# A change to a kernel

A Trainium2 kernel in Tile for eight cores. Each change is traced through the code before it is run; then its result is given, and at the end why.

## The inputs

From the reference program:

~~~python
D_MODEL = 2048
BATCH = 1
SEQ = 256
DEPTH = 1
A_HEADS = 8
A_HEAD_DIM = 128
A_WIDTH = A_HEADS * A_HEAD_DIM
MOBA_BLOCK = 256
MOBA_TOPK = 3
MOBA_Q_CHUNK = 16
REL_BUCKETS = 32
REL_MAX_EXACT = 16
REL_MAX_DIST = 128
B_HEADS = 8
B_KEY_DIM = 128
B_VAL_DIM = 128
B_FWIDTH = B_HEADS * B_KEY_DIM
B_IWIDTH = B_HEADS * B_VAL_DIM
HGRN_CHUNK = 64
D_FF = ((8 * D_MODEL // 3 + 255) // 256) * 256
PLE_DIM = 256
NORM_EPS = 1e-6
IN_SIZES = (A_WIDTH, A_WIDTH, A_WIDTH, B_FWIDTH, B_FWIDTH, B_IWIDTH, B_IWIDTH, D_MODEL, D_MODEL)
IN_WIDTH = sum(IN_SIZES)
kernel_name = "hybrid_moba_hgrn2_gated_block"
_first_inputs = setup_float32
_narrow_inputs = setup_float32
~~~

The reference program's inputs, by name, type and shape, before any split over the cores:

~~~text
x: bfloat16 [1, 256, 2048]
p: bfloat16 [1, 1, 256, 256]
norm_mix: bfloat16 [1, 2048]
w_in: bfloat16 [1, 2048, 11264]
hgrn_norm: bfloat16 [1, 1024]
w_proj_a: bfloat16 [1, 1024, 2048]
w_proj_b: bfloat16 [1, 1024, 2048]
w_out: bfloat16 [1, 2048, 2048]
norm_ffn: bfloat16 [1, 2048]
w_gate_up: bfloat16 [1, 2048, 11264]
w_down: bfloat16 [1, 5632, 2048]
w_ple: bfloat16 [1, 256, 2048]
w_ple_gate: bfloat16 [1, 2048, 2048]
rel_bias: bfloat16 [32, 8]
hgrn_lb_logits: bfloat16 [2, 1024]
norm_final: bfloat16 [2048]
~~~

## The kernel

This version passes the check below.

~~~python
import math
from contextlib import ExitStack
import ml_dtypes
import numpy as np
from concourse import bass, mybir
ALL = ("core_a", "core_b", "hbm")
F32, BF = mybir.dt.float32, mybir.dt.bfloat16
AF, OP = mybir.ActivationFunctionType, mybir.AluOpType
NEG = -1.0e30
EPS = 1e-6
D, S, KT = 2048, 256, 16
FF, FS = 5632, 704
GROUPS = [list(range(8))]
def input_shard_spec():
    return {
        "norm_ffn": (None, ALL),
        "hgrn_norm": (None, ALL),
        "hgrn_lb_logits": (None, ALL),
        "rel_bias": (None, ALL),
        "norm_final": (ALL,),
        "w_proj_a": (None, None, ALL),
        "w_proj_b": (None, None, ALL),
        "w_out": (None, None, ALL),
        "w_down": (None, None, ALL),
        "w_ple": (None, None, ALL),
        "w_ple_gate": (None, None, ALL),
    }
def _bucket_onehot():
    table = np.zeros((33, 384), np.float32)
    for j in range(384):
        n = 255 - j
        if n < 0:
            table[32, j] = 1.0
            continue
        if n < 16:
            b = n
        else:
            b = 16 + int(np.float32(np.log(np.float32(n) / np.float32(16))) / np.float32(math.log(8.0)) * np.float32(16))
            b = min(b, 31)
        table[b, j] = 1.0
    return table
def kernel(tc, ins, outs):
    nc = tc.nc
    out = outs[0]
    V, A, P, T, G = nc.vector, nc.scalar, nc.gpsimd, nc.tensor, nc.sync
    pid = G.partition_id()
    pid_p, pid_a, pid_v = P.partition_id(), A.partition_id(), V.partition_id()
    ET = mybir.EngineType
    c_ident = nc.inline_tensor(np.eye(128).astype(ml_dtypes.bfloat16), name="c_ident")
    c_mask = nc.inline_tensor(np.triu(np.ones((128, 128))).astype(ml_dtypes.bfloat16), name="c_mask")
    c_oh = nc.inline_tensor(_bucket_onehot().astype(ml_dtypes.bfloat16), name="c_oh")
    skew = nc.dram_tensor("skew", [128 * 384], BF)
    with ExitStack() as es:
        cst = es.enter_context(tc.sbuf_pool(name="cst", bufs=1))
        wp = es.enter_context(tc.sbuf_pool(name="wp", bufs=1))
        ex = es.enter_context(tc.sbuf_pool(name="ex", bufs=1))
        wk = es.enter_context(tc.sbuf_pool(name="wk", bufs=1))
        ps = es.enter_context(tc.psum_pool(name="ps", bufs=1))
        ya_all = ex.tile([128, 8, 256], BF, name="ya_all")
        yb_all = ex.tile([128, 8, 256], BF, name="yb_all")
        mx_all = [ex.tile([128, 8, 256], BF, name=f"mx_all{h}") for h in range(2)]
        h2_t = ex.tile([128, 2, 8, 258], BF, name="h2_t")
        h2_all = [h2_t[:, h] for h in range(2)]
        a01_all = [ex.tile([128, 8, 256], BF, name=f"a01_all{h}") for h in range(2)]
        act_all = {i: ex.tile([128, 8, 256], BF, name=f"act_all{i}") for i in (2, 3, 4)}
        hg_all, hg_src = a01_all[0], act_all[4]
        rem_all = ex.tile([64, 8, 256], BF, name="rem_all")
        x2_all, fin_all = mx_all, h2_all
        def acc(name):
            return ps.tile([128, 512], F32, name=name, tag="acc", bufs=4)
        def aux(name, shape, dt=F32):
            return ps.tile(shape, dt, name=name, tag="aux", bufs=4)
        def t1(name):
            return wk.tile([128, 256], F32, name=name, tag="t1", bufs=11)
        def w8(name):
            return wp.tile([128, 16, 256], BF, name=name, tag="w8", bufs=6)
        es.enter_context(tc.manual_schedule(engines={ET.PE, ET.Activation, ET.SP, ET.Pool, ET.DVE}))
        st0 = cst.tile([16, 128], BF, name="st0")
        A.dma_start(out=st0[:], in_=ins["norm_mix"][0, :].rearrange("(k p) -> k p", p=128))
        ident = cst.tile([128, 128], BF, name="ident")
        A.dma_start(out=ident[:], in_=c_ident[:, :])
        x_sb = wp.tile([128, 2, 2048], BF, name="x_sb", tag="w8", bufs=6)
        def load_x(h):
            G.dma_start(out=x_sb[:, :, 1024 * h:1024 * h + 1024], in_=ins["x"][0, :, 1024 * h:1024 * h + 1024].rearrange("(t p) c -> p t c", p=128))
        A.preload_act_table_set("silu_and_others")
        st = cst.tile([5, 128], BF, name="st")
        A.dma_start(out=st[0:2, :], in_=ins["norm_ffn"][0, :].rearrange("(k p) -> k p", p=128))
        A.dma_start(out=st[2:3, :], in_=ins["hgrn_norm"][:, :])
        A.dma_start(out=st[3:5, :], in_=ins["hgrn_lb_logits"][:, :])
        oh = cst.tile([33, 384], BF, name="oh")
        A.dma_start(out=oh[:], in_=c_oh[:, :])
        rb = cst.tile([32, 1], BF, name="rb")
        A.dma_start(out=rb[:], in_=ins["rel_bias"][:, :])
        mask = cst.tile([128, 128], BF, name="mask")
        A.dma_start(out=mask[:], in_=c_mask[:, :])
        loads = []
        DEP = mybir.DependencyInfo(mybir.DependencyClass.Sync, mybir.DependencyReason.DATA)
        def raw(i):
            return i.ins if hasattr(i, "ins") else i
        def load(dst, src, after=None, lim=2):
            i = raw(G.dma_start(out=dst, in_=src))
            if len(loads) >= lim:
                tc.add_manual_dep(i, loads[-lim].name, DEP)
            if after is not None:
                tc.add_manual_dep(i, raw(after).name, DEP)
            loads.append(i)
        def load_k(dst, src, parts=2, after=None, lim=2):
            n = dst.shape[1] // parts
            for j in range(parts):
                load(dst[:, n * j:n * j + n, :], src[128 * n * j:128 * n * (j + 1), :].rearrange("(k p) c -> p k c", p=128), after=after, lim=lim)
        w_in = ins["w_in"]
        whg = [w8(f"w_hg{i}") for i in range(2)]
        def load_hg(i, j):
            load(whg[i][:, 8 * j:8 * j + 8, :], w_in[0, 1024 * j:1024 * j + 1024, bass.ds(pid * 512 + (3072 + 256 * i), 256)].rearrange("(k p) c -> p k c", p=128))
        load_x(0)
        load_hg(0, 0)
        load_x(1)
        load_hg(0, 1)
        load_hg(1, 0)
        load_hg(1, 1)
        base = {"qa": 0, "ka": 1024, "va": 2048}
        blocks = {}
        wkq = w8("w_kq")
        wva = wp.tile([128, 16, 128], BF, name="w_va")
        for n, v in (("ka", wkq[:, :, 0:128]), ("qa", wkq[:, :, 128:256]), ("va", wva[:])):
            load_k(v, w_in[0, :, bass.ds(pid * 128 + base[n], 128)])
            blocks[n] = v
        gate_w = []
        for i, off in enumerate((7168, 9216)):
            g = w8(f"w_gate{i}")
            load_k(g[:], w_in[0, :, bass.ds(pid * 256 + off, 256)])
            gate_w.append(g)
        wpab = w8("wpab")
        load(wpab[:, 0:8, :], ins["w_proj_a"][0].rearrange("(k p) c -> p k c", p=128))
        load(wpab[:, 8:16, :], ins["w_proj_b"][0].rearrange("(k p) c -> p k c", p=128))
        p_sb = wk.tile([128, 2, 256], BF, name="p_sb")
        load(p_sb[:], ins["p"][0, 0].rearrange("(t p) c -> p t c", p=128))
        wple = wp.tile([128, 2, 256], BF, name="wple")
        load(wple[:], ins["w_ple"][0].rearrange("(k p) c -> p k c", p=128))
        wo = w8("wo")
        load_k(wo[:], ins["w_out"][0])
        with tc.collective(
            replica_groups=GROUPS, sems=18,
            shared_outs=[t[:] for t in (ya_all, yb_all, *mx_all, h2_t, *a01_all, *act_all.values(), rem_all)],
        ) as cc:
            sem_i = iter(cc.sems)
            def gather(dst, src):
                s = next(sem_i)
                inc = cc.remote_dma_broadcast_einops(dst, src, remote_sem=s, repeat="R p f -> S p R f")
                cc.wait_inc(s, inc, acquire=[dst])
            ones_f = cst.tile([128, 256], F32, name="ones_f")
            V.memset(ones_f[:], 1.0)
            ones_b = cst.tile([128, 128], BF, name="ones_b")
            V.memset(ones_b[:], 1.0)
            neghalf = cst.tile([128, 2], F32, name="neghalf")
            V.memset(neghalf[:], -0.5)
            epsc = cst.tile([128, 1], F32, name="epsc")
            V.memset(epsc[:], EPS)
            bst = wk.tile([128, 4, 1], F32, name="bst")
            V.memset(bst[:, 0, :], 0.0)
            kd = [wk.tile([128, 128 * (n // 2 + 1)], BF, name=f"kn{n}") for n in range(4)]
            V.memset(kd[0][:, 64:128], 0.0)
            V.memset(kd[2][:, 192:256], 0.0)
            rbx = cst.tile([33, 128], BF, name="rbx")
            V.memset(rbx[:], NEG)
            def rows_to_cols(rows, n, name):
                p = aux(f"p_{name}", [128, n], BF)
                T.transpose(p[:], rows[:], ident[0:n, 0:n])
                c = cst.tile([128, n], F32, name=name)
                V.tensor_copy(c[:], p[:])
                return c
            def warm(n):
                w = aux("warm", [128, 256])
                for _ in range(n):
                    T.matmul(w[:], ones_b[:], xT[0][:], start=True, stop=True)
            def pow_rstd(s, name, n):
                V.tensor_scalar(s, s, 1.0 / D, EPS, op0=OP.mult, op1=OP.add)
                r = wk.tile([128, n], F32, name=name)
                P.tensor_tensor(r[:], s, neghalf[:, 0:n], op=OP.pow)
                return r
            gmix = rows_to_cols(st0, 16, "gmix")
            ssx = wk.tile([128, 4], F32, name="ssx")
            xT = []
            def x_half(h):
                for k in range(8 * h, 8 * h + 8):
                    pt = aux(f"ptx{k}", [128, 256], BF)
                    for t in range(2):
                        T.transpose(pt[:, 128 * t:128 * t + 128], x_sb[:, t, 128 * k:128 * k + 128], ident[:])
                    xk = wk.tile([128, 256], BF, name=f"xT{k}")
                    V.tensor_scalar(xk[:], pt[:], gmix[:, k:k + 1], None, op0=OP.mult)
                    xT.append(xk)
                for t in range(2):
                    A.activation(act_all[2][:].rearrange("p r t -> p (r t)")[:, 0:1024], x_sb[:, t, 1024 * h:1024 * h + 1024], AF.Square, accum_out=ssx[:, 2 * h + t:2 * h + t + 1])
            def hg_part(b, j):
                for k in range(8 * j, 8 * j + 8):
                    T.matmul(p_hg[b][:, 0:256], whg[b // 2][:, k, 128 * (b % 2):128 * (b % 2) + 128], xT[k][:], start=(k == 0), stop=(k == KT - 1))
            p_hg = [acc(f"p_hg{b}") for b in range(4)]
            x_half(0)
            hg_part(0, 0)
            hg_part(1, 0)
            x_half(1)
            xres = wk.tile([128, 2, 256], BF, name="xres")
            P.tensor_copy(xres[:], x_sb[:, :, bass.ds(pid_p * 256, 256)])
            hg_part(0, 1)
            hg_part(1, 1)
            cols = rows_to_cols(st, 5, "cols")
            V.tensor_copy(rbx[0:32, :], rb[:].to_broadcast([32, 128]))
            lbe = wk.tile([128, 4], F32, name="lbe")
            V.tensor_tensor(lbe[:, 0:1], cols[:, 3:4], cols[:, 4:5], op=OP.subtract)
            A.activation(lbe[:, 1:2], lbe[:, 0:1], AF.Tanh, scale=0.5)
            sx = wk.tile([128, 2], F32, name="sx")
            V.tensor_tensor(sx[:], ssx[:, 0:2], ssx[:, 2:4], op=OP.add)
            rs = pow_rstd(sx[:], "rs", 2)
            V.tensor_scalar(lbe[:, 2:3], lbe[:, 1:2], 0.25, 0.75, op0=OP.mult, op1=OP.add)
            V.tensor_scalar(lbe[:, 3:4], lbe[:, 1:2], -0.25, 0.25, op0=OP.mult, op1=OP.add)
            dgx = t1("dgx")
            for t in range(2):
                V.tensor_scalar(dgx[:, 128 * t:128 * t + 128], ident[:], rs[:, t:t + 1], None, op0=OP.mult)
            hg_part(2, 0)
            pu = aux("pu", [128, 384])
            T.matmul(pu[:], rbx[:], oh[:], start=True, stop=True)
            u_sb = wk.tile([128, 384], BF, name="u_sb")
            A.copy(u_sb[:], pu[:])
            A.dma_start(out=skew[:].rearrange("(p w) -> p w", p=128), in_=u_sb[:])
            pb = aux("rbc_ps", [128, 256])
            T.matmul(pb[:], ones_f[:, 0:128], dgx[:], start=True, stop=True)
            rbc = wk.tile([128, 256], F32, name="rbc")
            V.tensor_copy(rbc[:], pb[:])
            hg_part(2, 1)
            hg_part(3, 0)
            hg_part(3, 1)
            hg = hg_src[:].rearrange("p (d b) t -> p d b t", d=2)
            for b in range(4):
                V.tensor_tensor(hg[:, 0, b, :], p_hg[b][:, 0:256], rbc[:], op=OP.mult)
                V.tensor_copy(hg[:, 1, b, :], hg[:, 0, b, :])
            s_hg = next(sem_i)
            inc = cc.remote_dma_broadcast_einops(hg_all[:], hg_src[:], remote_sem=s_hg, rearrange="R p S f -> S p R f")
            cc.wait_inc(s_hg, inc, acquire=[hg_all[:]])
            def proj_t(w, name, mid=None):
                a = acc(name)
                for k in range(KT):
                    if k == 8 and mid is not None:
                        mid()
                    T.matmul(a[:, 0:256], w[:, k, :], xT[k][:], start=(k == 0), stop=(k == KT - 1))
                return a
            def proj_v(w, name, t):
                a = acc(f"{name}{t}")
                for k in range(KT):
                    T.matmul(a[:, 0:128], xT[k][:, 128 * t:128 * t + 128], w[:, k, :], start=(k == 0), stop=(k == KT - 1))
                o = wk.tile([128, 128], BF, name=f"{name}_sb{t}")
                A.activation(o[:], a[:, 0:128], AF.Copy, scale=rs[:, t:t + 1])
                return o
            def evac_r(a, name):
                o = wk.tile([128, 256], BF, name=name)
                V.tensor_tensor(o[:], a[:, 0:256], rbc[:], op=OP.mult)
                return o
            kT = evac_r(proj_t(blocks["ka"], "p_ka"), "kT")
            qT = evac_r(proj_t(blocks["qa"], "p_qa"), "qT")
            def mine(typ, p):
                return hg_all[:].rearrange("p r t -> p (r t)")[:, bass.ds((p // 4) * 256 + 512 * typ, 256)]
            tmat = wk.tile([128, 256], BF, name="tmat")
            A.dma_start(out=tmat[:], in_=bass.AP(skew[:].tensor, 127, [[383, 128], [1, 256]]))
            fth = t1("fth")
            A.activation(fth[:], mine(1, pid_a), AF.Tanh, scale=0.5)
            gsl = wk.tile([128, 256], F32, name="gsl")
            A.activation(gsl[:], mine(3, pid_a), AF.Silu)
            A.preload_act_table_set("natural_log_exp_and_others")
            f = t1("f")
            V.tensor_scalar(f[:], fth[:], lbe[:, 3:4], lbe[:, 2:3], op0=OP.mult, op1=OP.add)
            lf = t1("lf")
            A.activation(lf[:], f[:], AF.Ln)
            kk = t1("kk")
            V.tensor_scalar(kk[:], f[:], -1.0, 1.0, op0=OP.mult, op1=OP.add)
            ibT = wk.tile([128, 256], BF, name="ibT")
            V.tensor_copy(ibT[:], mine(2, pid_v))
            V.tensor_scalar(gsl[:], gsl[:], cols[:, 2:3], None, op0=OP.mult)
            pls = []
            for t in range(2):
                pl = aux(f"pl{t}", [128, 128 * (t + 1)])
                T.matmul(pl[:], qT[:, 128 * t:128 * t + 128], kT[:, 0:128 * (t + 1)], start=True, stop=True)
                pls.append(pl)
            va = [proj_v(blocks["va"], "va", t) for t in range(2)]
            B = t1("B")
            V.tensor_tensor_scan(B[:], ones_f[:], lf[:], 0.0, OP.mult, OP.add)
            V.tensor_copy(bst[:, 1:4, 0], B[:, 63:192:64])
            bl = t1("bl")[:].rearrange("p (n c) -> p n c", n=4)
            V.tensor_tensor(bl, B[:].rearrange("p (n c) -> p n c", n=4), bst[:].to_broadcast([128, 4, 64]), op=OP.subtract)
            kes = []
            for n in range(4):
                ke = t1(f"ke{n}")[:, 0:64 * (n + 1)]
                A.activation(ke, B[:, 0:64 * (n + 1)], AF.Exp, scale=-1.0, bias=bst[:, n, :])
                kes.append(ke)
            eb = t1("eb")
            A.activation(eb[:], bl.rearrange("p n c -> p (n c)"), AF.Exp)
            pes, sms = [], []
            for t in range(2):
                n = 128 * (t + 1)
                lg = t1(f"lg{t}")[:, 0:n]
                V.scalar_tensor_tensor(lg, pls[t][:], 1.0 / math.sqrt(128.0), tmat[:, 256 - n:256], op0=OP.mult, op1=OP.add)
                nm = wk.tile([128, 1], F32, name=f"nm{t}")
                V.tensor_reduce(nm[:], lg, mybir.AxisListType.X, OP.max, negate=True)
                pe = wk.tile([128, n], BF, name=f"pe{t}")
                sm = wk.tile([128, 1], F32, name=f"sm{t}")
                A.activation(pe[:], lg, AF.Exp, bias=nm[:], accum_out=sm[:])
                pes.append(pe)
                sms.append(sm)
            for n in range(4):
                w = 64 * (n + 1)
                V.tensor_tensor(kd[n][:, 0:w], kk[:, 0:w], kes[n], op=OP.mult)
            qd = wk.tile([128, 256], BF, name="qd")
            V.tensor_tensor(qd[:], mine(0, pid_v), eb[:], op=OP.mult)
            gts = [wk.tile([128, 2, 256], F32, name=f"gt{i}") for i in range(2)]
            def gate(i, m, mid=None):
                a = proj_t(gate_w[i][:, :, 128 * m:128 * m + 128], f"p_g{i}{m}", mid)
                V.tensor_tensor(gts[i][:, m, :], a[:, 0:256], rbc[:], op=OP.mult)
            gate(0, 0)
            pvb = aux("pvb", [128, 256], BF)
            for t in range(2):
                T.transpose(pvb[:, 128 * t:128 * t + 128], ibT[:, 128 * t:128 * t + 128], ident[:])
            vb = wk.tile([128, 2, 128], BF, name="vb")
            V.tensor_copy(vb[:].rearrange("p t c -> p (t c)"), pvb[:])
            pa0 = aux("pa0", [128, 256])
            pa1 = aux("pa1", [128, 128])
            for n in range(4):
                T.matmul(pa0[:, 64 * n:64 * n + 64], kd[n][:, 0:128], qd[:, 64 * n:64 * n + 64], start=True, stop=True)
            for n in (2, 3):
                T.matmul(pa1[:, 64 * (n - 2):64 * (n - 1)], kd[n][:, 128:256], qd[:, 64 * n:64 * n + 64], start=True, stop=True)
            a0 = wk.tile([128, 256], BF, name="a0")
            a1 = wk.tile([128, 128], BF, name="a1")
            V.tensor_tensor(a0[:, 0:128], pa0[:, 0:128], mask[:], op=OP.mult)
            A.copy(a0[:, 128:256], pa0[:, 128:256])
            V.tensor_tensor(a1[:], pa1[:], mask[:], op=OP.mult)
            dgs = []
            for t in range(2):
                ri = wk.tile([128, 1], F32, name=f"ri{t}")
                V.reciprocal(ri[:], sms[t][:])
                dg = wk.tile([128, 128], BF, name=f"dga{t}")
                V.tensor_scalar(dg[:], ident[:], ri[:], None, op0=OP.mult)
                dgs.append(dg)
            po = aux("po", [128, 256])
            osq = wk.tile([128, 256], BF, name="osq")
            og = t1("og")
            pT = {}
            def mid():
                T.matmul(po[:, 0:128], vb[:, 0, :], a0[:, 0:128], start=True, stop=True)
                T.matmul(po[:, 128:256], vb[:, 0, :], a0[:, 128:256], start=True, stop=False)
                T.matmul(po[:, 128:256], vb[:, 1, :], a1[:], start=False, stop=True)
                A.activation(osq[:], po[:], AF.Square)
                V.tensor_tensor(og[:], po[:], gsl[:], op=OP.mult)
                pp = aux("pp", [128, 384])
                for j, (t, k) in enumerate(((0, 0), (1, 0), (1, 1))):
                    T.matmul(pp[:, 128 * j:128 * j + 128], pes[t][:, 128 * k:128 * k + 128], dgs[t][:], start=True, stop=True)
                o = wk.tile([128, 384], BF, name="pT")
                V.tensor_copy(o[:], pp[:])
                pT["o"] = o
            gate(0, 1, mid)
            pos = aux("pos", [128, 256])
            T.matmul(pos[:], ones_b[:], osq[:], start=True, stop=True)
            oln = t1("oln")
            A.activation(oln[:], pos[:], AF.Ln, scale=1.0 / 128, bias=epsc[:])
            orr = t1("orr")
            A.activation(orr[:], oln[:], AF.Exp, scale=-0.5)
            py = aux("py", [128, 256])
            o = pT["o"]
            T.matmul(py[:, 0:128], va[0][:], o[:, 0:128], start=True, stop=True)
            T.matmul(py[:, 128:256], va[0][:], o[:, 128:256], start=True, stop=False)
            T.matmul(py[:, 128:256], va[1][:], o[:, 256:384], start=False, stop=True)
            yaT = wk.tile([128, 256], BF, name="yaT")
            V.tensor_copy(yaT[:], py[:])
            gather(ya_all[:], yaT[:])
            ybT = wk.tile([128, 256], BF, name="ybT")
            V.tensor_tensor(ybT[:], og[:], orr[:], op=OP.mult)
            gather(yb_all[:], ybT[:])
            A.preload_act_table_set("silu_and_others")
            gate(1, 0)
            gate(1, 1)
            for i in range(2):
                for m in range(2):
                    A.activation(gts[i][:, m, :], gts[i][:, m, :], AF.Tanh, scale=0.5)
            def half(t, h):
                return t[:, :, 128 * h:128 * h + 128]
            def v3(t):
                return t.rearrange("p (m t) -> p m t", m=2)
            def proj_y(i, h):
                a = acc(f"p_m{i}{h}")
                for m in range(2):
                    for r in range(8):
                        T.matmul(a[:, 128 * m:128 * m + 128], wpab[:, 8 * i + r, 128 * m:128 * m + 128],
                                 (ya_all, yb_all)[i][:, r, 128 * h:128 * h + 128], start=(r == 0), stop=(r == 7))
                o = t1(f"mxp{i}{h}")
                V.scalar_tensor_tensor(v3(o[:]), half(gts[i], h), 1.0, v3(a[:, 0:256]), op0=OP.add, op1=OP.mult)
                return o
            def load_gu(c0, which, j, **kw):
                t = wgu[c0]
                cw = t.shape[3]
                load(t[:, 8 * j:8 * j + 8, which, :], ins["w_gate_up"][0, 1024 * j:1024 * j + 1024, bass.ds(pid * FS + FF * which + c0, cw)].rearrange("(k p) c -> p k c", p=128), **kw)
            for h in range(2):
                ma = proj_y(0, h)
                mb = proj_y(1, h)
                mx = wk.tile([128, 256], BF, name=f"mx{h}")
                mx_i = V.tensor_tensor(mx[:], ma[:], mb[:], op=OP.add)
                gather(mx_all[h][:], mx[:])
                if h == 0:
                    wgu = {c0: wp.tile([128, 16, 2, cw], BF, name=f"wgu{c0}") for c0, cw in ((0, 256), (256, 448))}
                load_gu(0, 0, h, after=mx_i)
            xrT = wk.tile([128, 2, 256], BF, name="xrT")
            pt = aux("p_xr", [128, 512], BF)
            for m in range(2):
                for t in range(2):
                    T.transpose(pt[:, 256 * m + 128 * t:256 * m + 128 * t + 128], xres[:, t, 128 * m:128 * m + 128], ident[:])
            A.copy(xrT[:].rearrange("p m t -> p (m t)"), pt[:])
            warm(4)
            x1T = wk.tile([128, 2, 256], F32, name="x1T")
            rs2 = []
            for h in range(2):
                hs = slice(128 * h, 128 * h + 128)
                h2 = wk.tile([128, 258], BF, name=f"h2{h}")
                x1s = wk.tile([128, 2, 128], BF, name=f"x1s{h}")
                pss = aux(f"pss{h}", [128, 1])
                for m in range(2):
                    a = acc(f"p_x1{m}{h}")
                    for k in range(KT):
                        T.matmul(a[:, 0:128], wo[:, k, 128 * m:128 * m + 128], mx_all[h][:, k // 2, 128 * (k % 2):128 * (k % 2) + 128], start=(k == 0), stop=(k == KT - 1))
                    V.scalar_tensor_tensor(x1T[:, m, hs], a[:, 0:128], 0.5, xrT[:, m, hs], op0=OP.mult, op1=OP.add)
                    A.activation(x1s[:, m, :], x1T[:, m, hs], AF.Square)
                    V.tensor_scalar(h2[:, 128 * m:128 * m + 128], x1T[:, m, hs], cols[:, m:m + 1], None, op0=OP.mult)
                for m in range(2):
                    T.matmul(pss[:], x1s[:, m, :], ones_b[:, 0:1], start=(m == 0), stop=(m == 1))
                V.tensor_copy(h2[:, 256:257], pss[:])
                h2_i = V.tensor_tensor(h2[:, 257:258], pss[:], h2[:, 256:257], op=OP.subtract)
                gather(h2_all[h], h2[:])
                if h == 0:
                    load_gu(0, 1, 0, after=h2_i, lim=2)
                    load_gu(0, 1, 1, lim=2)
            for which in range(2):
                for j in range(2):
                    load_gu(256, which, j, lim=2)
            gfin = cst.tile([128, 256], BF, name="gfin")
            load(gfin[:], ins["norm_final"][:].unsqueeze(0).to_broadcast([128, 256]))
            starts = [0, 128, 256, 384, 512]
            wd_full = []
            wdv = ins["w_down"][0].rearrange("(r f) c -> f r c", f=FS)
            wd_tiles = [w8(f"wd{i}") for i in range(3)]
            for i, s0 in enumerate(starts):
                v = wd_tiles[i // 2][:, 8 * (i % 2):8 * (i % 2) + 8, :]
                load(v, wdv[s0:s0 + 128])
                wd_full.append(v)
            wd_rem = wd_tiles[2][:, 8:12, :]
            for par in range(2):
                load(wd_rem[64 * par:64 * par + 64], wdv[640:704, par::2, :])
            wg = w8("wg")
            load_k(wg[:], ins["w_ple_gate"][0])
            def rstd_of(parts, name):
                s = wk.tile([128, 1], F32, name=name)
                V.tensor_reduce(s[:], parts, mybir.AxisListType.XY, OP.add)
                return pow_rstd(s[:], name + "_r", 1)
            pTt = wk.tile([128, 2, 256], BF, name="pTt")
            pt = aux("p_pt", [128, 512], BF)
            for m in range(2):
                for t in range(2):
                    T.transpose(pt[:, 256 * m + 128 * t:256 * m + 128 * t + 128], p_sb[:, t, 128 * m:128 * m + 128], ident[:])
            A.copy(pTt[:].rearrange("p m t -> p (m t)"), pt[:])
            ple = wk.tile([128, 2, 256], F32, name="ple")
            for t in range(2):
                a = aux(f"p_ple{t}", [128, 256])
                for k in range(2):
                    T.matmul(a[:], pTt[:, k, 128 * t:128 * t + 128], wple[:, k, :], start=(k == 0), stop=(k == 1))
                A.activation(ple[:, t, :], a[:], AF.Copy, scale=0.5)
            warm(4)
            r2 = wk.tile([128, 256], F32, name="r2")
            def gu_mm(a, lhs, h, n=128):
                for k in range(KT):
                    if h is None:
                        T.matmul(a[0:n, 0:256].rearrange("p (h t) -> p h t", h=2), lhs(k), h2_t[:, :, k // 2, 128 * (k % 2):128 * (k % 2) + 128], start=(k == 0), stop=(k == KT - 1))
                    else:
                        T.matmul(a[0:n, 128 * h:128 * h + 128], lhs(k), h2_all[h][:, k // 2, 128 * (k % 2):128 * (k % 2) + 128], start=(k == 0), stop=(k == KT - 1))
            def wcol(which, i):
                w = wgu[0 if i < 2 else 256]
                c = starts[i] - (0 if i < 2 else 256)
                return lambda k: w[:, k, which, c:c + 128]
            def act_of(g, u, r, o, n, name, w):
                gr = t1(name + "_g")[0:n, 0:w]
                V.tensor_tensor(gr, g, r[0:n], op=OP.mult)
                sl = t1(name + "_s")[0:n, 0:w]
                A.activation(sl, gr, AF.Silu)
                ur = t1(name + "_u")[0:n, 0:w]
                V.tensor_tensor(ur, u[0], u[1], op=OP.mult)
                V.tensor_tensor(o, sl, ur, op=OP.mult)
            a01 = [wk.tile([128, 256], BF, name=f"a01{h}") for h in range(2)]
            ar = wk.tile([64, 256], BF, name="act_r")
            arts = []
            rss = []
            for h in range(2):
                hs = slice(128 * h, 128 * h + 128)
                gs = [acc(f"p_gg{i}{h}") for i in range(2)]
                for i in range(2):
                    gu_mm(gs[i], wcol(0, i), h)
                rs2 = rstd_of(h2_all[h][:, :, 256:258], f"rs2{h}")
                rss.append(rs2)
                dg2 = wk.tile([128, 128], F32, name=f"dg2{h}")
                V.tensor_scalar(dg2[:], ident[:], rs2[:], None, op0=OP.mult)
                pr2 = aux(f"pr2{h}", [128, 128])
                T.matmul(pr2[:], ones_f[:, 0:128], dg2[:], start=True, stop=True)
                V.tensor_copy(r2[:, hs], pr2[:])
                for i in range(2):
                    u = acc(f"p_uu{i}{h}")
                    gu_mm(u, wcol(1, i), h)
                    act_of(gs[i][:, hs], (u[:, hs], r2[:, hs]), r2[:, hs], a01[h][:, 128 * i:128 * i + 128], 128, f"a{i}{h}", 128)
                gather(a01_all[h][:], a01[h][:])
            rem2 = wk.tile([128, 4, 256], BF, name="rem2")
            gs = {}
            for i in (2, 3, 4):
                gs[i] = acc(f"p_gg{i}")
                gu_mm(gs[i], wcol(0, i), None)
            for h in range(2):
                pr = aux(f"p_rem{h}", [128, 128])
                for k in range(KT):
                    T.matmul(pr[:].rearrange("p (w c) -> p w c", w=2), h2_all[h][:, k // 2, 128 * (k % 2):128 * (k % 2) + 128], wgu[256][:, k, :, 384:448], start=(k == 0), stop=(k == KT - 1))
                sl = wk.tile([128, 64], F32, name=f"slr{h}")
                A.activation(sl[:], pr[:, 0:64], AF.Silu, scale=rss[h][:])
                art = wk.tile([128, 64], BF, name=f"art{h}")
                V.scalar_tensor_tensor(art[:], pr[:, 64:128], rss[h][:], sl[:], op0=OP.mult, op1=OP.mult)
                arts.append(art)
            for i in (2, 3, 4):
                u = acc(f"p_uu{i}")
                gu_mm(u, wcol(1, i), None)
                if i == 2:
                    for h in range(2):
                        pt = aux(f"p_art{h}", [64, 128], BF)
                        T.transpose(pt[:], arts[h][:], ident[:])
                        V.tensor_copy(ar[:, 128 * h:128 * h + 128], pt[:])
                    gather(rem_all[:], ar[:])
                o = wk.tile([128, 256], BF, name=f"act{i}")
                act_of(gs[i][:, 0:256], (u[:, 0:256], r2[:]), r2[:], o[:], 128, f"a{i}", 256)
                gather(act_all[i][:], o[:])
                if i == 3:
                    for par in range(2):
                        A.copy(rem2[64 * par:64 * par + 64], rem_all[:, par::2, :])
            x2s = []
            for h in range(2):
                hs = slice(128 * h, 128 * h + 128)
                kts = []
                for i in (0, 1):
                    kts += [(wd_full[i][:, r, :], a01_all[h][:, r, 128 * i:128 * i + 128]) for r in range(8)]
                kts += [(wd_rem[:, r, :], rem2[:, r, hs]) for r in range(4)]
                for i in (2, 3, 4):
                    kts += [(wd_full[i][:, r, :], act_all[i][:, r, hs]) for r in range(8)]
                pd = [acc(f"p_d{m}{h}") for m in range(2)]
                order = [(j, m) for j in range(44) for m in range(2)] if h == 0 else [(j, m) for m in range(2) for j in range(44)]
                for j, m in order:
                    T.matmul(pd[m][:, 0:128], kts[j][0][:, 128 * m:128 * m + 128], kts[j][1], start=(j == 0), stop=(j == 43))
                x2 = wk.tile([128, 256], BF, name=f"x2{h}")
                for m in range(2):
                    V.tensor_tensor(x2[:, 128 * m:128 * m + 128], pd[m][:, 0:128], x1T[:, m, hs], op=OP.add)
                gather(x2_all[h][:], x2[:])
                x2s.append(x2)
            for h in range(2):
                pn = aux(f"p_x2n{h}", [128, 256], BF)
                for m in range(2):
                    T.transpose(pn[:, 128 * m:128 * m + 128], x2s[h][:, 128 * m:128 * m + 128], ident[:])
                x2n = wk.tile([128, 256], F32, name=f"x2n{h}")
                A.copy(x2n[:], pn[:])
                a = acc(f"p_pg{h}")
                for k in range(KT):
                    T.matmul(a[:, 0:256], x2_all[h][:, k // 2, 128 * (k % 2):128 * (k % 2) + 128], wg[:, k, :], start=(k == 0), stop=(k == KT - 1))
                th = t1(f"th{h}")
                A.activation(th[:], a[:, 0:256], AF.Tanh, scale=0.5)
                V.scalar_tensor_tensor(th[:], th[:], 1.0, ple[:, h, :], op0=OP.add, op1=OP.mult)
                x3 = t1(f"x3{h}")
                V.tensor_tensor(x3[:], th[:], x2n[:], op=OP.add)
                fin = wk.tile([128, 258], BF, name=f"fin{h}")
                ss3 = wk.tile([128, 1], F32, name=f"ss3{h}")
                jk = t1(f"jk{h}")
                A.activation(jk[:], x3[:], AF.Square, accum_out=ss3[:])
                V.tensor_tensor(fin[:, 0:256], x3[:], gfin[:], op=OP.mult)
                V.tensor_copy(fin[:, 256:257], ss3[:])
                V.tensor_tensor(fin[:, 257:258], ss3[:], fin[:, 256:257], op=OP.subtract)
                gather(fin_all[h], fin[:])
            o_all = w8("o_all")
            A.preload_act_table_set("sqrt_and_others")
            for h in range(2):
                s3 = wk.tile([128, 1], F32, name=f"s3{h}")
                V.tensor_reduce(s3[:], fin_all[h][:, :, 256:258], mybir.AxisListType.XY, OP.add)
                A.activation(s3[:], s3[:], AF.Sqrt, scale=1.0 / D, bias=epsc[:])
                rs3 = wk.tile([128, 1], F32, name=f"rs3{h}")
                V.reciprocal(rs3[:], s3[:])
                for q in range(2):
                    o = o_all[:, 8 * h + 4 * q:8 * h + 4 * q + 4, :]
                    V.tensor_scalar(o, fin_all[h][:, 4 * q:4 * q + 4, 0:256], rs3[:], None, op0=OP.mult)
                    (A if q else G).dma_start(out=out[0, 128 * h:128 * h + 128, 1024 * q:1024 * q + 1024].rearrange("p (r c) -> p r c", r=4), in_=o)
~~~

## The check

Each version is built for the chip and then run in the instruction-level simulator with its race detector on. The run must end, and the outputs must be finite and agree with the reference within bounds. A version can fail by a data race, a semaphore race, a deadlock, NaN or inf, wrong values, a read of memory that it has not written, or a refusal by the build. The simulator fills memory that was never written with NaN and refuses most reads of bytes that still belong to an earlier tile. Tile gives a tile its slot at its first write; tiles of one tag take their slots in the order in which the code first writes them, while other ready work may be reordered; a deadlock over slots is found when the kernel is built.

## Change 1, to the kernel above

~~~diff
--- before.py
+++ after.py
@@ -139,6 +139,13 @@
         load(wple[:], ins["w_ple"][0].rearrange("(k p) c -> p k c", p=128))
         wo = w8("wo")
         load_k(wo[:], ins["w_out"][0])
+        wgu = {c0: wp.tile([128, 16, 2, cw], BF, name=f"wgu{c0}") for c0, cw in ((0, 256), (256, 448))}
+        def load_gu(c0, which, j, **kw):
+            t = wgu[c0]
+            cw = t.shape[3]
+            load(t[:, 8 * j:8 * j + 8, which, :], ins["w_gate_up"][0, 1024 * j:1024 * j + 1024, bass.ds(pid * FS + FF * which + c0, cw)].rearrange("(k p) c -> p k c", p=128), **kw)
+        load_gu(0, 0, 0)
+        load_gu(0, 0, 1)
         with tc.collective(
             replica_groups=GROUPS, sems=18,
             shared_outs=[t[:] for t in (ya_all, yb_all, *mx_all, h2_t, *a01_all, *act_all.values(), rem_all)],
@@ -158,6 +165,10 @@
             V.memset(epsc[:], EPS)
             bst = wk.tile([128, 4, 1], F32, name="bst")
             V.memset(bst[:, 0, :], 0.0)
+            h2s = [wk.tile([128, 258], BF, name=f"h2{h}") for h in range(2)]
+            fins = [wk.tile([128, 258], BF, name=f"fin{h}") for h in range(2)]
+            for q in (*h2s, *fins):
+                V.memset(q[:, 257:258], 0.0)
             kd = [wk.tile([128, 128 * (n // 2 + 1)], BF, name=f"kn{n}") for n in range(4)]
             V.memset(kd[0][:, 64:128], 0.0)
             V.memset(kd[2][:, 192:256], 0.0)
@@ -178,6 +189,9 @@
                 r = wk.tile([128, n], F32, name=name)
                 P.tensor_tensor(r[:], s, neghalf[:, 0:n], op=OP.pow)
                 return r
+            w0 = aux("warm0", [128, 128])
+            for _ in range(30):
+                T.matmul(w0[:], ones_b[:], ones_b[:], start=True, stop=True)
             gmix = rows_to_cols(st0, 16, "gmix")
             ssx = wk.tile([128, 4], F32, name="ssx")
             xT = []
@@ -203,29 +217,29 @@
             P.tensor_copy(xres[:], x_sb[:, :, bass.ds(pid_p * 256, 256)])
             hg_part(0, 1)
             hg_part(1, 1)
+            sx = wk.tile([128, 2], F32, name="sx")
+            V.tensor_tensor(sx[:], ssx[:, 0:2], ssx[:, 2:4], op=OP.add)
+            rs = pow_rstd(sx[:], "rs", 2)
+            dgx = t1("dgx")
+            for t in range(2):
+                V.tensor_scalar(dgx[:, 128 * t:128 * t + 128], ident[:], rs[:, t:t + 1], None, op0=OP.mult)
+            pb = aux("rbc_ps", [128, 256])
+            T.matmul(pb[:], ones_f[:, 0:128], dgx[:], start=True, stop=True)
+            rbc = wk.tile([128, 256], F32, name="rbc")
+            V.tensor_copy(rbc[:], pb[:])
+            hg_part(2, 0)
             cols = rows_to_cols(st, 5, "cols")
             V.tensor_copy(rbx[0:32, :], rb[:].to_broadcast([32, 128]))
             lbe = wk.tile([128, 4], F32, name="lbe")
             V.tensor_tensor(lbe[:, 0:1], cols[:, 3:4], cols[:, 4:5], op=OP.subtract)
             A.activation(lbe[:, 1:2], lbe[:, 0:1], AF.Tanh, scale=0.5)
-            sx = wk.tile([128, 2], F32, name="sx")
-            V.tensor_tensor(sx[:], ssx[:, 0:2], ssx[:, 2:4], op=OP.add)
-            rs = pow_rstd(sx[:], "rs", 2)
             V.tensor_scalar(lbe[:, 2:3], lbe[:, 1:2], 0.25, 0.75, op0=OP.mult, op1=OP.add)
             V.tensor_scalar(lbe[:, 3:4], lbe[:, 1:2], -0.25, 0.25, op0=OP.mult, op1=OP.add)
-            dgx = t1("dgx")
-            for t in range(2):
-                V.tensor_scalar(dgx[:, 128 * t:128 * t + 128], ident[:], rs[:, t:t + 1], None, op0=OP.mult)
-            hg_part(2, 0)
             pu = aux("pu", [128, 384])
             T.matmul(pu[:], rbx[:], oh[:], start=True, stop=True)
             u_sb = wk.tile([128, 384], BF, name="u_sb")
             A.copy(u_sb[:], pu[:])
             A.dma_start(out=skew[:].rearrange("(p w) -> p w", p=128), in_=u_sb[:])
-            pb = aux("rbc_ps", [128, 256])
-            T.matmul(pb[:], ones_f[:, 0:128], dgx[:], start=True, stop=True)
-            rbc = wk.tile([128, 256], F32, name="rbc")
-            V.tensor_copy(rbc[:], pb[:])
             hg_part(2, 1)
             hg_part(3, 0)
             hg_part(3, 1)
@@ -286,12 +300,18 @@
             bl = t1("bl")[:].rearrange("p (n c) -> p n c", n=4)
             V.tensor_tensor(bl, B[:].rearrange("p (n c) -> p n c", n=4), bst[:].to_broadcast([128, 4, 64]), op=OP.subtract)
             kes = []
+            eb = t1("eb")
             for n in range(4):
-                ke = t1(f"ke{n}")[:, 0:64 * (n + 1)]
-                A.activation(ke, B[:, 0:64 * (n + 1)], AF.Exp, scale=-1.0, bias=bst[:, n, :])
+                w = 64 * (n + 1)
+                if n == 2:
+                    A.activation(eb[:], bl.rearrange("p n c -> p (n c)"), AF.Exp)
+                ke = t1(f"ke{n}")[:, 0:w]
+                A.activation(ke, B[:, 0:w], AF.Exp, scale=-1.0, bias=bst[:, n, :])
                 kes.append(ke)
-            eb = t1("eb")
-            A.activation(eb[:], bl.rearrange("p n c -> p (n c)"), AF.Exp)
+                V.tensor_tensor(kd[n][:, 0:w], kk[:, 0:w], ke, op=OP.mult)
+                if n == 2:
+                    qd = wk.tile([128, 256], BF, name="qd")
+                    V.tensor_tensor(qd[:], mine(0, pid_v), eb[:], op=OP.mult)
             pes, sms = [], []
             for t in range(2):
                 n = 128 * (t + 1)
@@ -304,11 +324,6 @@
                 A.activation(pe[:], lg, AF.Exp, bias=nm[:], accum_out=sm[:])
                 pes.append(pe)
                 sms.append(sm)
-            for n in range(4):
-                w = 64 * (n + 1)
-                V.tensor_tensor(kd[n][:, 0:w], kk[:, 0:w], kes[n], op=OP.mult)
-            qd = wk.tile([128, 256], BF, name="qd")
-            V.tensor_tensor(qd[:], mine(0, pid_v), eb[:], op=OP.mult)
             gts = [wk.tile([128, 2, 256], F32, name=f"gt{i}") for i in range(2)]
             def gate(i, m, mid=None):
                 a = proj_t(gate_w[i][:, :, 128 * m:128 * m + 128], f"p_g{i}{m}", mid)
@@ -390,19 +405,12 @@
                 o = t1(f"mxp{i}{h}")
                 V.scalar_tensor_tensor(v3(o[:]), half(gts[i], h), 1.0, v3(a[:, 0:256]), op0=OP.add, op1=OP.mult)
                 return o
-            def load_gu(c0, which, j, **kw):
-                t = wgu[c0]
-                cw = t.shape[3]
-                load(t[:, 8 * j:8 * j + 8, which, :], ins["w_gate_up"][0, 1024 * j:1024 * j + 1024, bass.ds(pid * FS + FF * which + c0, cw)].rearrange("(k p) c -> p k c", p=128), **kw)
             for h in range(2):
                 ma = proj_y(0, h)
                 mb = proj_y(1, h)
                 mx = wk.tile([128, 256], BF, name=f"mx{h}")
                 mx_i = V.tensor_tensor(mx[:], ma[:], mb[:], op=OP.add)
                 gather(mx_all[h][:], mx[:])
-                if h == 0:
-                    wgu = {c0: wp.tile([128, 16, 2, cw], BF, name=f"wgu{c0}") for c0, cw in ((0, 256), (256, 448))}
-                load_gu(0, 0, h, after=mx_i)
             xrT = wk.tile([128, 2, 256], BF, name="xrT")
             pt = aux("p_xr", [128, 512], BF)
             for m in range(2):
@@ -414,7 +422,7 @@
             rs2 = []
             for h in range(2):
                 hs = slice(128 * h, 128 * h + 128)
-                h2 = wk.tile([128, 258], BF, name=f"h2{h}")
+                h2 = h2s[h]
                 x1s = wk.tile([128, 2, 128], BF, name=f"x1s{h}")
                 pss = aux(f"pss{h}", [128, 1])
                 for m in range(2):
@@ -426,8 +434,7 @@
                     V.tensor_scalar(h2[:, 128 * m:128 * m + 128], x1T[:, m, hs], cols[:, m:m + 1], None, op0=OP.mult)
                 for m in range(2):
                     T.matmul(pss[:], x1s[:, m, :], ones_b[:, 0:1], start=(m == 0), stop=(m == 1))
-                V.tensor_copy(h2[:, 256:257], pss[:])
-                h2_i = V.tensor_tensor(h2[:, 257:258], pss[:], h2[:, 256:257], op=OP.subtract)
+                h2_i = V.tensor_copy(h2[:, 256:257], pss[:])
                 gather(h2_all[h], h2[:])
                 if h == 0:
                     load_gu(0, 1, 0, after=h2_i, lim=2)
@@ -441,13 +448,13 @@
             wd_full = []
             wdv = ins["w_down"][0].rearrange("(r f) c -> f r c", f=FS)
             wd_tiles = [w8(f"wd{i}") for i in range(3)]
+            wd_rem = wd_tiles[2][:, 8:12, :]
+            for par in range(2):
+                load(wd_rem[64 * par:64 * par + 64], wdv[640:704, par::2, :])
             for i, s0 in enumerate(starts):
                 v = wd_tiles[i // 2][:, 8 * (i % 2):8 * (i % 2) + 8, :]
                 load(v, wdv[s0:s0 + 128])
                 wd_full.append(v)
-            wd_rem = wd_tiles[2][:, 8:12, :]
-            for par in range(2):
-                load(wd_rem[64 * par:64 * par + 64], wdv[640:704, par::2, :])
             wg = w8("wg")
             load_k(wg[:], ins["w_ple_gate"][0])
             def rstd_of(parts, name):
@@ -495,7 +502,7 @@
                 gs = [acc(f"p_gg{i}{h}") for i in range(2)]
                 for i in range(2):
                     gu_mm(gs[i], wcol(0, i), h)
-                rs2 = rstd_of(h2_all[h][:, :, 256:258], f"rs2{h}")
+                rs2 = rstd_of(h2_all[h][:, :, 256:257], f"rs2{h}")
                 rss.append(rs2)
                 dg2 = wk.tile([128, 128], F32, name=f"dg2{h}")
                 V.tensor_scalar(dg2[:], ident[:], rs2[:], None, op0=OP.mult)
@@ -568,19 +575,16 @@
                 V.scalar_tensor_tensor(th[:], th[:], 1.0, ple[:, h, :], op0=OP.add, op1=OP.mult)
                 x3 = t1(f"x3{h}")
                 V.tensor_tensor(x3[:], th[:], x2n[:], op=OP.add)
-                fin = wk.tile([128, 258], BF, name=f"fin{h}")
-                ss3 = wk.tile([128, 1], F32, name=f"ss3{h}")
+                fin = fins[h]
                 jk = t1(f"jk{h}")
-                A.activation(jk[:], x3[:], AF.Square, accum_out=ss3[:])
+                A.activation(jk[:], x3[:], AF.Square, accum_out=fin[:, 256:257])
                 V.tensor_tensor(fin[:, 0:256], x3[:], gfin[:], op=OP.mult)
-                V.tensor_copy(fin[:, 256:257], ss3[:])
-                V.tensor_tensor(fin[:, 257:258], ss3[:], fin[:, 256:257], op=OP.subtract)
                 gather(fin_all[h], fin[:])
             o_all = w8("o_all")
             A.preload_act_table_set("sqrt_and_others")
             for h in range(2):
                 s3 = wk.tile([128, 1], F32, name=f"s3{h}")
-                V.tensor_reduce(s3[:], fin_all[h][:, :, 256:258], mybir.AxisListType.XY, OP.add)
+                V.tensor_reduce(s3[:], fin_all[h][:, :, 256:257], mybir.AxisListType.XY, OP.add)
                 A.activation(s3[:], s3[:], AF.Sqrt, scale=1.0 / D, bias=epsc[:])
                 rs3 = wk.tile([128, 1], F32, name=f"rs3{h}")
                 V.reciprocal(rs3[:], s3[:])
~~~

### Trace

1. Hunks in diff order.
 - `wgu` and `load_gu` move above the collective, and two loads for `which=0` lose `after=mx_i`. The pool is `wp`, the queue SP.
 - `h2s` and `fins` (four [128, 258] BF tiles in `wk`) are created early, with column 257 set to zero.
 - Thirty matmuls write `warm0` (tag aux, one bank).
 - `sx`, `rs`, `dgx`, `pb` and `rbc` move before `hg_part(2, 0)`; `cols` and `lbe` come after it.
 - `eb`, the `kd` products and `qd` move into the `kes` loop (tag t1).
 - The old `load_gu` lines go. `h2` comes from `h2s`, and its residual column is no longer computed.
 - The `wd_rem` loads go before the `wd_full` loads (tag w8).
 - `rs2` reduces column 256 only.
 - `ss3` goes; `accum_out` writes `fin[:, 256:257]` in BF; `s3` reduces column 256 only.

2. Early `wgu` loads. Does SP now wait on something that waits on SP? The w8 tag has 6 slots: `x_sb`, two `whg`, `wkq`, two gates. `wpab` is seventh and needs `x_sb` released by its transposes, the squares and `P.tensor_copy(xres...)`. `wo` is eighth and needs `whg[0]`, released by `hg_part(1, 1)`. All of those depend only on earlier loads. The new loads write `wgu0`, which has its own tag, and their only added dependency is `loads[-2]`. For `load_gu(0, 0, 0)` that is the first half of `wo`; for the next, the second half. No wait points forward. The later `load_gu(0, 1, 0, after=h2_i)` still precedes `gu_mm(u, wcol(1, i), h)`, and its gate half covers k 0–7 and 8–15 at columns `pid * 704`, 256 wide, as before. `wgu` is defined before every use; the removed `mx_i` dependency only delayed a load into a tile with no earlier reader.

3. `w8` order at the tail. `wd_rem` is `wd_tiles[2][:, 8:12, :]`, so `wd2` is now first written before `wd0` and `wd1`. First writes nine to twelve are `wd2`, `wd0`, `wd1`, `wg`, against released `whg[1]`, `wkq`, `gate0`, `gate1`. The last readers are `hg_part(3, 1)`, `proj_t` of ka and qa, and the two gates. None waits for a `wd` load; `gate(1, 1)` runs before any `wd` reader. Index i=4 writes `wd2[:, 0:8]`, disjoint from 8:12, and 12:16 is never read. `o_all` is thirteenth and finds `wpab` free after `proj_y(1, 1)`.

4. `warm0`. Its operand `ones_b` is set by a DVE memset listed above it. The output is [128, 128] F32, 512 bytes in one bank, every matmul with `start=True`. Nobody reads it, so its release depends on PE alone. aux has 4 slots, so the fifth aux tile (`ptx2`, after `warm0`, `p_gmix`, `ptx0` and `ptx1`) waits only for those matmuls. PE writes stay in issue order, as the Trainium skill says of matmuls, and a reuser on the same engine follows them.

5. Moved norm block. `sx` reads all four columns of `ssx`, written by the ACT squares inside `x_half(0)` and `x_half(1)`, both already emitted. Pool then runs `pow`, after the `xres` copy, which waits only for x loads. DVE builds `dgx`, and PE runs `pb` after `hg_part(1, 1)`. DVE copies `rbc`, then waits for the `cols` transpose that PE issues after `hg_part(2, 0)`. `hg_part(2, 0)` needs `xT` and `whg[1]` only. ACT `Tanh` needs `lbe[:, 0:1]`, and `A.copy(u_sb...)` follows it. Is there a loop such as DVE on PE on DVE? `pb` needs `dgx`, earlier on DVE; `pu` needs `rbx`, written before `lbe`. Every edge points back. `pb`, `p_cols` and `pu` only permute their aux order, each with one prompt reader. `hg` reads `rbc` later.

6. t1, 11 slots, first-write order: dgx, fth, f, lf, kk, B, bl, ke0, ke1, eb, ke2, then ke3, lg0, lg1, og. The eleventh is `ke2`; `ke3` takes a slot released by `pb`'s matmul, `lg0` that of `fth`, `lg1` that of `f`, and `og` that of `lf`, released by the scan. First trip n=0: ACT writes `ke0` of 64 columns, DVE writes `kd[0][:, 0:64]`, whose 64:128 is memset. n=2: `eb`, then `ke2` of 192 columns, then `qd` from `hg_all` and `eb`. Last, n=3: 256 columns into `kd[3]`. ACT does not wait on these DVE products before `pe0`, whose `nm` follows them; DVE waits only on earlier ACT results. `bl` is written before the loop and `eb` before `qd`, so no read moves above its writer. The matmuls on `kd` and `qd` come later still.

7. `h2` column 257. The gather sends all 258 columns: 0:256 from two `tensor_scalar`, 256 from `pss`, 257 from the early memset. Nothing in the source is unwritten. `rstd_of(h2_all[h][:, :, 256:257])` sums eight BF partials into F32. Are the values still close? BF rounds each positive partial by at most about 0.2 to 0.4 percent, so the root moves by under 0.2 percent, comparable to the BF rounding of `h2` itself and partly averaged.

8. `fin`. `A.activation(jk[:], x3[:], AF.Square, accum_out=fin[:, 256:257])` writes a BF output. The Trainium skill says ACT sums fp32 results in its accumulator, so only the final store rounds. The column is at byte 512, aligned, and `tensor_tensor` writes the neighbouring 0:256, disjoint bytes; the gather follows both. Does the builder object to a BF accumulator output? The Trainium skill describes bf16 or fp32 and the accumulator output working alike for the tables, but does not name a build rule; the printed lines show no refusal, so this stays the open point.

9. `fin_all` shares memory with `h2_t`. A core sends `fin` after receiving every core's `x2`, which follows that core's `h2` reads in `gu_mm` and `p_rem`; `rs2` is read earlier still, since `r2` feeds the activations. The narrower reads do not alter that chain. Space: `warm0` apart, the same tiles under other positions, with `ss3` gone.

10. Weighing. No order, slot or unwritten read fails. The riskiest new access is the BF `accum_out`; its bytes are disjoint from its neighbours and its sum is kept in fp32, and the lost residual costs about a tenth of a percent. The forecast is a pass, with a builder refusal of that operand as the main remaining doubt.

Verdict before the run: it passes the check (chance of passing: 77 in 100).

### Result

The version was refused by the build.

~~~text
ValueError: Not accumulating in float32! This might be a precision bug. Fix or silence `with nc.allow_low_precision(reason=...):`
~~~

## Trying a fix

Step 8 left this open. Change 1 replaced F32 `ss3` with `accum_out=fin[:, 256:257]`; `fin` is BF, so the sum does not go out in float32. Restore an F32 output, then round by copy before the gather. The other printed `accum_out` operands (`ssx`, `sm`) and `tensor_reduce` outputs are F32.

~~~diff
--- before.py
+++ after.py
@@ -577,7 +577,9 @@
                 V.tensor_tensor(x3[:], th[:], x2n[:], op=OP.add)
                 fin = fins[h]
+                ss3 = wk.tile([128, 1], F32, name=f"ss3{h}")
                 jk = t1(f"jk{h}")
-                A.activation(jk[:], x3[:], AF.Square, accum_out=fin[:, 256:257])
+                A.activation(jk[:], x3[:], AF.Square, accum_out=ss3[:])
                 V.tensor_tensor(fin[:, 0:256], x3[:], gfin[:], op=OP.mult)
+                V.tensor_copy(fin[:, 256:257], ss3[:])
                 gather(fin_all[h], fin[:])
             o_all = w8("o_all")
~~~

ACT now accumulates into F32 `ss3`, as in the passing kernel, and DVE rounds it once into column 256. The two [128, 1] tiles were in the original pool too. Column 257 stays zero and the residual stays dropped. The copy waits only for an earlier activation. What remains is a second fault that the refusal hid, in the early loads, the `w8` order or the value bounds; none shows in the trace. Chance of passing: 86 in 100.

The patched version passed the check.

The run confirms that the F32 `ss3` cures the refusal for the check; the patched version was not run on a chip. It adds no order beyond the data's own. It gives up the direct store into `fin`: each half again has an F32 tile and a DVE copy, while the residual stays dropped. The early loads, the warm-up and the moved norm block passed with it, but no run tested any of them alone.

## Why change 1 failed

The rule is the builder's and comes from the refusal itself: an activation's accumulator output must be float32 unless the code stands inside `nc.allow_low_precision`, and no printed line opens that. A plain copy accumulates nothing, so `V.tensor_copy` may store the finished sum in bfloat16. Before the change the F32 tile `ss3` stood between the sum and `fin`, and protected these lines.

On a chip. The build refuses this version, so no program exists and nothing reaches a chip.

The trace in hindsight. Step 8 reached the right line and asked the right question: "Does the builder object to a BF accumulator output?" It left that open because "the printed lines show no refusal", and step 10 forecast a pass with this as the main doubt. What the Trainium skill says of the accumulator describes what the engine computes; the refusal is a check of the builder.

A hint was in print: the check's list of failures includes a refusal by the build, and the code before the change kept F32 `ss3`, `sm` and `ssx` for every `accum_out`, and F32 `s` and `s3` for the add reductions.

The patched version passed, so no second fault was hidden behind the refusal in what the check tests, and the forecast in step 10 that order, slots and values hold is borne out there.

To carry over. When a change redirects an `accum_out` or a reduction's sum into a packed message tile, check that tile's dtype: the builder here refuses an activation's `accum_out` that is not float32 unless `nc.allow_low_precision` covers it.
